# A change to a kernel

A Trainium2 kernel in Tile. Each change is traced through the code before it is run; then its result is given, and at the end why.

## The inputs

From the reference program:

~~~python
D_MODEL = 1024
BATCH = 1
SEQ = 512
DEPTH = 1
MEM_LEN = 256
MLA_HEADS = 8
QK_NOPE = 64
QK_ROPE = 32
V_HEAD = 64
Q_LORA = 256
KV_LORA = 256
ROPE_THETA = 10000.0
Q_BLOCK = 128
S5_GROUP_CH = 16
S5_WIDTH = 512
S5_GROUPS = S5_WIDTH // S5_GROUP_CH
S5_STATE = 64
DT_MIN = 1e-3
DT_MAX = 1e-1
XATTN_HEADS = 4
XATTN_HEAD_DIM = 128
N_EXPERTS = 64
TOP_K = 8
N_EXPERT_GROUPS = 8
TOPK_GROUPS = 4
EXPERT_FF = 256
SHARED_FF = 256
ROUTED_SCALE = 2.5
MOE_BLOCK = 128
LN_EPS = 1e-5
RMS_EPS = 1e-6
DEEPNORM_ALPHA = (2.0 * DEPTH) ** 0.25
DEEPNORM_BETA = (8.0 * DEPTH) ** -0.25
IN_SIZES = (Q_LORA, KV_LORA, QK_ROPE, S5_WIDTH, D_MODEL, D_MODEL)
IN_WIDTH = sum(IN_SIZES)
IN_OFFSETS = tuple(int(v) for v in np.cumsum(IN_SIZES)[:-1])
kernel_name = "hybrid_mla_s5_gated_deepnorm_moe"
_first_inputs = setup_inputs
_narrow_inputs = setup_inputs
~~~

The reference program's inputs, by name, type and shape:

~~~text
x: float32 [1, 512, 1024]
mem: float32 [1, 256, 1024]
positions: int32 [1, 512]
w_in: float32 [1, 1024, 3104]
q_norm_g: float32 [1, 256]
kv_norm_g: float32 [1, 256]
w_uq: float32 [1, 256, 768]
w_ukv: float32 [1, 256, 1024]
w_mla_o: float32 [1, 512, 1024]
s5_a_re: float32 [1, 32, 64]
s5_a_im: float32 [1, 32, 64]
s5_log_dt: float32 [1, 32]
s5_b_re: float32 [1, 32, 64, 16]
s5_b_im: float32 [1, 32, 64, 16]
s5_c_re: float32 [1, 32, 16, 64]
s5_c_im: float32 [1, 32, 16, 64]
s5_d: float32 [1, 512]
w_s5_glu: float32 [1, 512, 2048]
w_out: float32 [1, 1024, 1024]
ln1_g: float32 [1, 1024]
ln1_b: float32 [1, 1024]
mem_ln_g: float32 [1, 1024]
mem_ln_b: float32 [1, 1024]
w_xq: float32 [1, 1024, 512]
w_xkv: float32 [1, 1024, 1024]
w_xo: float32 [1, 512, 1024]
ln2_g: float32 [1, 1024]
ln2_b: float32 [1, 1024]
w_router: float32 [1, 1024, 64]
router_bias: float32 [1, 64]
w_exp_gu: float32 [1, 64, 1024, 512]
w_exp_down: float32 [1, 64, 256, 1024]
w_sh_gu: float32 [1, 1024, 512]
w_sh_down: float32 [1, 256, 1024]
ln3_g: float32 [1, 1024]
ln3_b: float32 [1, 1024]
~~~

## The kernel

This version passes the check below. Parts that the changes do not touch are left out, as marked.

~~~python
import math
from contextlib import ExitStack
import numpy as np
import concourse.bass as bass
from concourse import mybir
from concourse._compat import with_exitstack
from concourse.masks import make_identity
F32 = mybir.dt.float32
F32R = mybir.dt.float32r
F16 = mybir.dt.float16
BF16 = mybir.dt.bfloat16
I32 = mybir.dt.int32
AF = mybir.ActivationFunctionType
OP = mybir.AluOpType
AX = mybir.AxisListType
PSUM = bass.MemoryType.PSUM
DRAM = bass.MemoryType.DRAM
P = 128
T = 512
NT = T // P
D = 1024
KD = D // P
MEM = 256
NMT = MEM // P
HEADS = 8
NOPE = 64
ROPE = 32
VH = 64
QL = 256
KVL = 256
S5W = 512
GI = 16
STEP = 4
CHUNKS = T // STEP
NI = 8
NJ = CHUNKS // NI
XH = 4
NE = 64
NG = 8
TOPK = 8
FF = 256
ALPHA = 2.0 ** 0.25
LN_EPS = 1e-5
RMS_EPS = 1e-6
ROUTED = 2.5
BIG = 1.0e30
OOB = 8192
LAG = 3
WQ = (1, 3)
PRB = 4
GLS = (2, 6, 10, 14, 20, 24, 28, 31)
CAP = 96
O_Q = 0
O_KV = 256
O_KR = 512
O_U = 544
O_GA = 1056
O_GB = 2080
TWO_PI = 2.0 * math.pi
PI_A = 6.28125
PI_B = math.floor((TWO_PI - PI_A) * 2.0 ** 21) / 2.0 ** 21
PI_C = TWO_PI - PI_A - PI_B
MAGIC = 12582912.0
LN2_A = 0.693359375
LN2_B = math.log(2.0) - LN2_A
PI_MAX = 3.1415925
DBG = None
AHEAD = 1500
AH = 4
AD = 4
NX = 4
GX = 3
DROT = ["en", "wraw", "gx", "wraw"]
UPS = (2, 1, 1, 1, 5, 1)
DNS = (0, 2)
AG = 4
NA = 3
MAN = {mybir.EngineType.PE, mybir.EngineType.Activation, mybir.EngineType.DVE}
GB = 55
LASTN = 2
CUT3 = 736
PXB = 4
TPOS = {"end": ((0,0),(0,1),(1,0),(1,1))}
LNP = ("GG","GG","VG","VV")
YAN = {62: 6, 63: 2}
TCK = dict(schedule_with_timeline_sim=True)
@with_exitstack
def layer(ctx, tc, x, mem, positions, w_in, q_norm_g, kv_norm_g, w_uq, w_ukv, w_mla_o,
# ... lines 89 to 92 left out
    V, S, G, PE = nc.vector, nc.scalar, nc.gpsimd, nc.tensor
    def dump(name, ap):
        if DBG is not None and name in DBG:
            nc.sync.dma_start(DBG[name], ap.bitcast(F32) if ap.dtype == F32R else ap)
    const = ctx.enter_context(tc.tile_pool(name="const", bufs=1))
    ring = ctx.enter_context(tc.tile_pool(name="ring", bufs=1))
    keep = ctx.enter_context(tc.tile_pool(name="keep", bufs=1))
    psum = ctx.enter_context(tc.tile_pool(name="psum", bufs=1, space=PSUM))
    dram = ctx.enter_context(tc.tile_pool(name="scratch", bufs=1, space=DRAM))
    def acc(name):
        return psum.tile([P, 512], F32, tag="acc", bufs=3, name=name)
    def fill(name):
        return psum.tile([P, 512], F32, tag="fill", bufs=1, name=name)
    def four(name):
        return [(acc if i < 3 else fill)(f"{name}{i}") for i in range(4)]
    def aux(name):
        return psum.tile([P, 512], F32, tag="aux", bufs=2, name=name)
    def trp(name):
        return psum.tile([P, 512], F32, tag="tr", bufs=2, name=name)
    def load(src, name, shape, place=None, eng=None):
        pool, tag, bufs = place or (ring, "wraw", 2)
        t = pool.tile([P, 2048], F32, tag=tag, bufs=bufs, name=name)
        a, b = shape
        v = t[:, :a * b].rearrange("p (a b) -> p a b", a=a)
        (eng or nc.sync).dma_start(v, src)
        return v
    def hilo(name, shape, place=None):
        a, b = shape
        pool, bufs = place or (ring, 2)
        h = pool.tile([P, 2048], F32R, tag="whi", bufs=bufs, name=name + "h")
        l = pool.tile([P, 2048], F32R, tag="wlo", bufs=bufs, name=name + "l")
        return tuple(z[:, :a * b].rearrange("p (a b) -> p a b", a=a) for z in (h, l))
    def split(h, l, src, eng=None):
        a = S.copy(h, src)
        b = (eng or V).tensor_tensor(l, src, h.bitcast(F32), OP.subtract)
        return a.ins, b.ins
    def weight(src, name, shape, place=None, eng=None, ahead=True):
        r = load(src, name + "r", shape)
        h, l = hilo(name, shape, place)
        with tc.high_priority(offset=AHEAD if ahead else 0):
            split(h, l, r, eng)
        return h, l
    def project(units, outs, lhs, rhs):
        n = sum(z[0].shape[1] for z in units)
        k0 = 0
        for u in units:
            kn = u[0].shape[1]
            for i, o in enumerate(outs):
                for k in range(kn):
                    lh, ll = lhs(i, k0 + k, u[0][:, k], u[1][:, k])
                    rh, rl = rhs(i, k0 + k, u[0][:, k], u[1][:, k])
                    mm3(o, lh, ll, rh, rl, k0 + k == 0, k0 + k == n - 1)
            k0 += kn
    def cols_of(m):
        return slice(m * P, (m + 1) * P)
    def by_weight(i, k, h, l):
        return h[:, cols_of(i)], l[:, cols_of(i)]
    def whole(i, k, h, l):
        return h, l
    def mm3(o, lh, ll, rh, rl, start, stop):
        PE.matmul(o, lh, rh, start=start, stop=False)
        PE.matmul(o, lh, rl, start=False, stop=False)
        PE.matmul(o, ll, rh, start=False, stop=stop)
    def rsqrt(name, v, eps, c=1.0):
        n = v.shape[1]
        w = const.tile([P, 4, 4], F32, tag="rsq", bufs=4, name=name)
# ... lines 159 to 172 left out
    ident = const.tile([P, P], F32, name="ident")
    make_identity(nc, ident)
    one1 = const.tile([1, P], F32, name="one1")
    G.memset(one1, 1.0)
    mix_stack = ExitStack()
    xin = mix_stack.enter_context(tc.tile_pool(name="xin", bufs=1))
# ... lines 179 to 181 left out
    for t in range(NT):
        a = xin.tile([P, D], F32, name=f"x{t}")
# ... lines 184 to 188 left out
    xh = keep.tile([P, KD, T], F32R, tag="big", bufs=2, name="xh")
    xl = keep.tile([P, KD, T], F32R, tag="big", bufs=2, name="xl")
# ... lines 191 to 198 left out
    def w_cols(c0, name, eng=None):
        return [weight(w_inv[:, 4 * q:4 * q + 4, c0:c0 + 512], f"{name}{q}", (4, 512), None, eng) for q in range(2)]
    c2_stack, cf_stack, cq_stack = ExitStack(), ExitStack(), ExitStack()
    c2p = c2_stack.enter_context(tc.tile_pool(name="c2p", bufs=1, side="right"))
    cfp = cf_stack.enter_context(tc.tile_pool(name="cfp", bufs=1, side="right"))
    mla = cq_stack.enter_context(tc.tile_pool(name="mla", bufs=1))
    identb = mla.tile([P, P], BF16, name="identb")
    V.tensor_copy(identb, ident)
    causal = mla.tile([P, P], BF16, name="causal")
# ... lines 208 to 210 left out
    def c2(name, dt=F32):
        return c2p.tile([P, T], dt, tag="c2", bufs=16, name=name)
    rows = cfp.tile([P, 512], F32, tag="m2", bufs=3, name="rows")[:20, :P]
    r0 = 0
    COL = {}
# ... lines 216 to 222 left out
    cols = const.tile([P, 20], F32, name="cols")
    V.tensor_copy(cols, tp[:, :20])
    def col(nm, k):
        return cols[:, COL[nm] + k:COL[nm] + k + 1]
    cf = cfp.tile([P, 4, T], F32, name="cf")
# ... lines 228 to 232 left out
    ssq = const.tile([P, NT, 2], F32, name="ssq")
    pls = four("pl")
    project(wq, pls, lambda i, k, h, l: (xh[:, k, cols_of(i)], xl[:, k, cols_of(i)]), whole)
    for t in range(NT):
        pl = pls[t]
        c = cfp.tile([P, 512], F32, tag="m2", bufs=3, name=f"lat{t}")
# ... lines 239 to 241 left out
        ms = const.tile([P, 2], F32, tag="ms", bufs=2, name=f"ms{t}")
# ... lines 243 to 253 left out
    s5 = s5k.enter_context(tc.tile_pool(name="s5", bufs=1))
    ujs = s5.tile([P, 2 * GI, STEP, 16], F32, tag="uy", name="ujs")
    wu = w_cols(O_U, "wu")
    def reduce_angle(ang, k, turn):
        V.tensor_scalar(k, ang, 1.0 / TWO_PI, turn, OP.mult, OP.add)
        V.tensor_scalar(k, k, MAGIC, None, OP.add)
        V.tensor_scalar(k, k, MAGIC, None, OP.subtract)
        for c in (PI_A, PI_B, PI_C):
            V.scalar_tensor_tensor(ang, k, -c, ang, OP.mult, OP.add)
    nat = s5.tile([P, 4, P], F32, tag="fac", name="nat")[:GI]
    nc.sync.dma_start(nat[:, 0, :], s5_a_re[0].rearrange("(a b) p -> a (b p)", b=2))
    nc.sync.dma_start(nat[:, 1, :], s5_a_im[0].rearrange("(a b) p -> a (b p)", b=2))
    ldt = s5.tile([GI, 2], F32, name="ldt")
# ... lines 267 to 272 left out
    sp = s5.tile([P, 16, GI], F32, name="sp")
    A_R, A_I, DT, MAG, TH, SN, CSN, KK, DEN, NR, T1, T2, CO_R, CO_I = range(14)
    def q(i):
        return sp[:, i, :]
    V.tensor_copy(sp[:, 0:3, :], tp[:, 0:3 * GI].rearrange("p (a b) -> p a b", a=3))
    def expo(v, r, k, p):
        V.tensor_scalar(r, v, -104.0, 89.0, OP.max, OP.min)
        V.tensor_scalar(k, r, 1.0 / math.log(2.0), MAGIC, OP.mult, OP.add)
        V.tensor_scalar(k, k, MAGIC, None, OP.subtract)
# ... lines 282 to 294 left out
    for dst, turn in ((SN, 0.0), (CSN, 0.25)):
        V.tensor_tensor(q(TH), q(A_I), q(DT), OP.mult)
        reduce_angle(q(TH), q(KK), turn)
        V.tensor_scalar(q(TH), q(TH), turn * TWO_PI, PI_MAX, OP.add, OP.min)
        V.tensor_scalar(q(TH), q(TH), -PI_MAX, None, OP.max)
        S.activation(q(dst), q(TH), AF.Sin)
    pw = s5.tile([P, 2, STEP + 1, GI], F32, name="pw")
# ... lines 302 to 318 left out
    tmpc = s5.tile([P, 4 * GI * 2], F32, name="tmpc")
# ... lines 320 to 336 left out
    ap = s5.tile([P, 2, NI + 1, GI], F32, name="ap")
# ... lines 338 to 342 left out
    api = s5.tile([P, 2, 2, GI], F32, name="api")
# ... lines 344 to 346 left out
    braw = s5.tile([P, 2, GI, 16], F32, tag="p2", bufs=1, name="braw")
    nc.sync.dma_start(braw[:, 0], s5_b_re[0].rearrange("(a b) p h -> (b p) a h", b=2))
    nc.sync.dma_start(braw[:, 1], s5_b_im[0].rearrange("(a b) p h -> (b p) a h", b=2))
    tmp3 = s5.tile([P, GI * 16], F32, name="tmp3")
    bb = s5.tile([P, 2, GI, 16], F32, name="bb")
# ... lines 352 to 357 left out
    cst = s5.tile([P, 2, GI, 16], F32, name="cst")
    for c, src in ((0, s5_c_re), (1, s5_c_im)):
        cn = s5.tile([P, 4, 2, 64], F32, tag="tpz", name=f"cn{c}")
# ... lines 361 to 370 left out
    dsb = s5.tile([P, 2 * GI * 16], F32, tag="p2", bufs=1, name="dsb")
    nc.sync.dma_start(dsb[:, :], s5_d[0:1, :].to_broadcast([P, 512]))
    dmask = s5.tile([P, 16], F32, name="dmask")
# ... lines 374 to 379 left out
    U = s5.tile([P, GI, NI, NJ], F32, name="U")
# ... lines 381 to 387 left out
    inv_row = cfp.tile([P, 512], F32, tag="m2", bufs=3, name="inv_row")[:1, :P]
# ... lines 389 to 393 left out
    trn_row = cfp.tile([P, 512], F32, tag="m2", bufs=3, name="trn_row")[:1, :P]
    G.memset(trn_row, 0.0)
    G.memset(trn_row[:, 64:96], 0.25)
    rc = const.tile([P, 2], F32, name="rope_cols")
# ... lines 398 to 401 left out
    cs = mla.tile([P, T], F32, name="cs")
    posi = cfp.tile([P, T], I32, tag="m2", bufs=3, name="posi")
    ang = cfp.tile([P, T], F32, tag="m2", bufs=3, name="ang")
# ... lines 405 to 410 left out
    ph = const.tile([P, 1], F32, name="phase")
    V.tensor_scalar(ph, rc[:, 1:2], TWO_PI, None, OP.mult)
    V.tensor_scalar(ang[h64], ang[h64], ph[h64], PI_MAX, OP.add, OP.min)
    V.tensor_scalar(ang[h64], ang[h64], -PI_MAX, None, OP.max)
    S.activation(cs[h64], ang[h64], AF.Sin)
    dump("cs", cs[h64])
    krr = load(w_inv[:, :, O_KR:O_KR + ROPE], "krr", (KD, ROPE))
    krw = ring.tile([P, 2048], F32R, tag="whi", bufs=2, name="krw")[:, :KD * P].rearrange("p (a b) -> p a b", a=KD)
    split(krw[:, :, 64:96], krw[:, :, 0:32], krr)
    for a, b in ((96, 80), (112, 64), (32, 16), (48, 0)):
        V.tensor_copy(krw[:, :, a:a + 16], krw[:, :, b:b + 16].bitcast(F32))
    pk = aux("pk")
    for k in range(KD):
        PE.matmul(pk, krw[:, k, :], xh[:, k, :], start=(k == 0), stop=False)
        PE.matmul(pk, krw[:, k, :], xl[:, k, :], start=False, stop=(k == KD - 1))
    kr = mla.tile([P, T], F32, name="kr")
    kr2 = cfp.tile([P, T], F32, tag="m2", bufs=3, name="kr2")
# ... lines 428 to 434 left out
    QG = GI // 4
    halves = [slice(0, 64), slice(64, 128)]
    tmp4 = tmp3
    bd = s5.tile([P, 2, QG, 2, STEP, 16], F32, name="bd")
    G.memset(bd, 0.0)
    tzs = [s5.tile([P, 2, STEP, QG, 16], F32, name=f"tz{Q}") for Q in range(4)]
    im01 = s5.tile([P, 2, 2, QG, P], F32, tag="uy", name="im01")
    ims = [im01[:, 0], im01[:, 1]] + [s5.tile([P, 2, QG, P], F32, name=f"im{Q}") for Q in (2, 3)]
    vv = s5.tile([P, 2, GI, NI + 1, NJ], F32, name="vv")
# ... lines 444 to 446 left out
    def factors(Q, p0, a, sign, name, E):
        qs = slice(Q * QG, (Q + 1) * QG)
        w = s5.tile([P, 2, QG, STEP, 16], F32, tag="fac", name=name)
# ... lines 450 to 460 left out
    for Q in range(4):
# ... lines 462 to 466 left out
        for c in range(2):
# ... lines 468 to 470 left out
            (S.copy if c else V.tensor_copy)(ims[Q][:, c], tp.rearrange("p (a b) -> p a b", a=4))
        pkc = aux(f"pkc{Q}")
        kc = pkc[:, :QG * 16].rearrange("p (g h) -> p g h", h=16)
        for g in range(QG):
# ... lines 475 to 477 left out
        ks = s5.tile([P, QG, 16], F32, tag="ks", bufs=2, name=f"ks{Q}")
# ... lines 479 to 489 left out
        for c in range(2):
            pv = aux(f"pv{Q}{c}")
            for k in range(QG):
                PE.matmul(pv[:, k * P:(k + 1) * P], ims[Q][:, c, k, :], U[:, Q * QG + k].rearrange("p i j -> p (i j)"),
                          start=True, stop=True)
            (S.copy if c else V.tensor_copy)(vv[:, c, qs, 1:NI + 1, :], pv.rearrange("p (a i j) -> p a i j", a=4, i=NI))
    tpz = s5.tile([P, 1024], F32, tag="tpz", name="tpz")
    zz = s5.tile([P, 2, GI, NJ], F32, name="zz")
# ... lines 498 to 517 left out
    ys = s5.tile([P, STEP, 2 * GI, 16], F32, tag="uy", name="ys")
# ... lines 519 to 526 left out
    for Q in (3, 0, 1, 2):
        qs = slice(Q * QG, (Q + 1) * QG)
        E = G if Q == 3 else V
# ... lines 530 to 539 left out
    for Q in range(4):
        py = aux(f"py{Q}")
        for k in range(QG):
            o = py[:, k * P:(k + 1) * P]
# ... lines 544 to 550 left out
    def gates():
        sg = []
        for i, c0 in enumerate((O_GA, O_GA + 512, O_GB, O_GB + 512)):
            wg = w_cols(c0, f"wg{i}", G if i in (0,3) else V)
            pg = four(f"pg{i}_")
            project(wg, pg, by_weight, lambda m, k, h, l: (xh[:, k, :], xl[:, k, :]))
            for m in range(4):
                g = c2(f"sg{i}{m}")
                S.activation(g, pg[m], AF.Sigmoid)
                sg.append(g)
        return sg
    sg = gates()
    yT = keep.tile([P, 2, 4, T], F32R, tag="big", bufs=2, name="yT")
# ... lines 564 to 574 left out
    att = at_stack.enter_context(tc.tile_pool(name="att", bufs=1))
    cT = att.tile([P, 2, 4, T], F32R, name="cT")
# ... lines 577 to 580 left out
    r2 = r2_stack.enter_context(tc.tile_pool(name="ring2", bufs=1, side="right"))
# ... lines 582 to 593 left out
    vt = att.tile([P, NT, HEADS * VH], F32, name="vt")
    def value(t):
        pv = acc(f"pvv{t}")
        for k in range(2):
            a, b = (z[:, 1, k].rearrange("p h c -> p (h c)") for z in (kvh, kvl))
            mm3(pv, cT[:, 0, 2 + k, t * P:(t + 1) * P], cT[:, 1, 2 + k, t * P:(t + 1) * P], a, b, k == 0, k == 1)
        S.copy(vt[:, t, :], pv)
    qT, kT = {}, {}
    def query(h):
        pq = acc(f"pq{h}")
        for k in range(2):
            mm3(pq, uh[:, k, h, :], ul[:, k, h, :], cT[:, 0, k, :], cT[:, 1, k, :], k == 0, k == 1)
        a = att.tile([P, T], F32, tag="qh", bufs=5, name=f"qh{h}")
        S.copy(a[0:64], pq[0:64])
        V.tensor_tensor(a[h64], pq[h64], cs[h64], OP.mult)
        qT[h] = a
    def key(h):
        pk = acc(f"pkn{h}")
        for k in range(2):
            a, b = (z[:, 0, k, h:h + 2, :].rearrange("p h c -> p (h c)") for z in (kvh, kvl))
            mm3(pk, a, b, cT[:, 0, 2 + k, :], cT[:, 1, 2 + k, :], k == 0, k == 1)
        for j in range(2):
            a = att.tile([P, T], F32, tag="kh", bufs=5, name=f"kh{h + j}")
            S.copy(a[0:64], pk[j * 64:j * 64 + 64])
            G.tensor_copy(a[h64], kr[h64])
            kT[h + j] = a
    def softmax(pool, name, ps, n, scale, pr):
        st = const.tile([P, 4], F32, tag="sm", bufs=6, name=name)
        V.tensor_reduce(st[:, 0:1], ps, AX.X, OP.max)
        V.tensor_scalar(st[:, 1:2], st[:, 0:1], -scale, None, OP.mult)
        marks[name[:4]] = S.activation(pr, ps, AF.Exp, bias=st[:, 1:2], scale=scale, accum_out=st[:, 2:3]).ins
        V.reciprocal(st[:, 3:4], st[:, 2:3])
        V.tensor_scalar(pr, pr, st[:, 3:4], None, OP.mult)
    aT = keep.tile([P, 2, 4, T], F32R, tag="big", bufs=2, name="aT")
    prs, pts, pos = {}, {}, {}
    def scores(h, qb):
        n = (qb + 1) * P
        ps = acc(f"ps{h}{qb}")
        PE.matmul(ps[:, :n], qT[h][:, qb * P:(qb + 1) * P], kT[h][:, :n], start=True, stop=False)
        PE.matmul(ps[:, n - P:n], identb, causal, start=False, stop=True)
        pr = att.tile([P, T], F32, tag="pr", bufs=PRB, name=f"pr{h}{qb}")
        softmax(att, f"sm{h}{qb}", ps[:, :n], n, 96.0 ** -0.5, pr[:, :n])
        prs[h, qb] = pr
    def turn_probs(h, qb):
        n = (qb + 1) * P
        if qb == 0:
            pts[h] = att.tile([P, NT, NT, P], F32, tag="pt", bufs=2, name=f"pt{h}")
        pr = prs.pop((h, qb))
        tp = trp(f"prT{h}{qb}")
        for kb in range(qb + 1):
            PE.transpose(tp[:, kb * P:(kb + 1) * P], pr[:, kb * P:(kb + 1) * P], ident)
        (S.copy if qb % 2 else V.tensor_copy)(pts[h][:, qb, 0:qb + 1, :], tp[:, :n].rearrange("p (a b) -> p a b", b=P))
    def mixed(h):
        hp, j = h // 2, h % 2
        if j == 0:
            pos[hp] = aux(f"po{hp}")
        pt = pts.pop(h)
        for kb in range(NT):
            PE.matmul(pos[hp][j * 64:j * 64 + 64, kb * P:], vt[:, kb, h * VH:(h + 1) * VH], pt[:, kb:, kb, :],
                      start=(kb == 0), stop=(kb == NT - 1))
        if j == 1:
            split(aT[:, 0, hp], aT[:, 1, hp], pos[hp])
    w_g = w_s5_glu[0].rearrange("(k p) n -> p k n", p=P)
    def glu_weight(mg, val):
        c0 = (0 if val else D) + mg * 512
        return weight(w_g[:, :, c0:c0 + 512], f"wg{val}{mg}", (4, 512), (r2, 1))
    def glu(wg, mg, m, val):
        M = 4 * mg + m
        pg = (fill if val else acc)(f"pgl{val}{M}")
        for k in range(4):
            mm3(pg, wg[0][:, k, cols_of(m)], wg[1][:, k, cols_of(m)], yT[:, 0, k], yT[:, 1, k], k == 0, k == 3)
        if val:
            V.tensor_tensor(sg[8 + M], pg, sg[8 + M], OP.mult)
        else:
            sgl = att.tile([P, T], F32, tag="sgl", bufs=2, name=f"sgl{M}")
            S.activation(sgl, pg, AF.Sigmoid)
            G.tensor_tensor(sg[8 + M], sg[8 + M], sgl, OP.mult)
    zero = mla.tile([P, P], F32, name="zero")
    G.memset(zero, 0.0)
    ysum = [dram.tile([T, D], F32, name=f"ysum{i}") for i in range(NA)]
# ... lines 674 to 676 left out
    with tc.manual_schedule(engines={mybir.EngineType.PE}):
# ... lines 678 to 693 left out
        for i in range(len(steps) + LAG + 1):
            if i < len(steps):
                scores(*steps[i])
                hp, r = i // 8 + 1, i % 8
                if hp < HEADS // 2 and r in (1, 3, 5):
                    (key if r == 5 else query)(2 * hp + (r == 3))
                if i in GLS:
                    glu(wg, n // 4, n % 4, 1)
                    n += 1
                    if n == 4:
                        wg = glu_weight(1, 1)
            if i >= LAG and i - LAG < len(steps):
                turn_probs(*steps[i - LAG])
            d = i - LAG - 1
            if d >= 0 and d % 4 == 3:
                mixed(d // 4)
    r2_stack.close()
# ... lines 711 to 713 left out
    xrp = ctx.enter_context(tc.tile_pool(name="xrp", bufs=1))
    def ybuf(name):
        return xrp.tile([P, D], F32, tag="y", bufs=4, name=name)
    post = po_stack.enter_context(tc.tile_pool(name="post", bufs=1))
    xa_stack = ExitStack()
    xap = xa_stack.enter_context(tc.tile_pool(name="xap", bufs=1))
# ... lines 720 to 724 left out
    def residual(w_list, kn, lh, ll, name, scale):
        for nh in range(2):
            w = w_list(nh)
            pr = four(f"{name}{nh}")
            project(w, pr, lambda t, k, h, l: (lh(k, t), ll(k, t)), whole)
            for t in range(NT):
                V.scalar_tensor_tensor(xr[t][:, nh * 512:(nh + 1) * 512], xr[t][:, nh * 512:(nh + 1) * 512], scale, pr[t],
                                       OP.mult, OP.add)
    def normalize(a, name, apply=True):
        st = const.tile([P, 2, 6], F32, tag="bn", bufs=4, name=name + "s")
        mv = const.tile([P, 2], F32, tag="mv", bufs=4, name=name + "m")
        for j in range(2):
            V.bn_stats(st[:, j, :], a[:, j * 512:(j + 1) * 512])
        V.bn_aggr(mv, st.rearrange("p a b -> p (a b)"))
        r = rsqrt(name, mv[:, 1:2], LN_EPS)
        if not apply:
            return mv[:, 0:1], r
        nb = const.tile([P, 1], F32, tag="nb", bufs=4, name=name + "b")
        V.scalar_tensor_tensor(nb, mv[:, 0:1], -1.0, r, OP.mult, OP.mult)
        S.activation(a, a, AF.Identity, scale=r, bias=nb)
    def transposed(a, name, g, b, h, l, pool):
        for q in range(2):
            tp = trp(f"{name}T{q}")
            tf = pool.tile([P, 4, P], F32, tag="tf", bufs=2, name=f"{name}f{q}")
            for k in range(4):
                kk = 4 * q + k
                PE.transpose(tp[:, k * P:(k + 1) * P], a[:, kk * P:(kk + 1) * P], ident)
            for k in range(4):
                kk = 4 * q + k
                S.activation(tf[:, k, :], tp[:, k * P:(k + 1) * P], AF.Identity, scale=col(g, kk), bias=col(b, kk))
            V.tensor_copy(h[:, 4 * q:4 * q + 4, :], tf)
            V.tensor_tensor(l[:, 4 * q:4 * q + 4, :], tf, h[:, 4 * q:4 * q + 4, :].bitcast(F32), OP.subtract)
    def affine(E, a, m, r, g, b, name):
        if E is V:
            V.scalar_tensor_tensor(a, a, m, g, OP.subtract, OP.mult)
            return V.scalar_tensor_tensor(a, a, r, b, OP.mult, OP.add).ins
        nb = const.tile([P, 1], F32, tag="nb", bufs=4, name=name + "b")
        V.scalar_tensor_tensor(nb, m, -1.0, r, OP.mult, OP.mult)
        S.activation(a, a, AF.Identity, scale=r, bias=nb)
        G.tensor_tensor(a, a, g, OP.mult)
        return G.tensor_tensor(a, a, b, OP.add).ins
# ... lines 766 to 781 left out
    def affine_rows(g, b, scale, name, pool):
        o = []
        for i, src in enumerate((g, b)):
            t = pool.tile([P, D], F32, tag="gb", bufs=2, name=f"{name}{i}")
            nc.sync.dma_start(t, src[0:1, :].to_broadcast([P, D]))
            if scale != 1.0:
                G.tensor_scalar(t, t, scale, None, OP.mult)
            o.append(t)
        return o
    w_o = w_mla_o[0].rearrange("(k p) n -> p k n", p=P)
    mh, ml = [], []
    for mg in range(2):
        wa = weight(w_o[:, :, mg * 512:(mg + 1) * 512], f"wo{mg}", (4, 512))
        for m in range(4):
            M = 4 * mg + m
# ... lines 797 to 801 left out
            mx = xap.tile([P, T], F32, tag="qx", bufs=4, name=f"mx{M}")
# ... lines 803 to 807 left out
    mmT = xap.tile([P, 2, KD, MEM], F32R, tag="mmT", name="mmT")
    for t in range(NMT):
        a = post.tile([P, D], F32, tag="gb", bufs=2, name=f"mem{t}")
# ... lines 811 to 818 left out
    ering = ctx.enter_context(tc.tile_pool(name="ering", bufs=1, side="right"))
    x1h = keep.tile([P, KD, T], F32R, tag="big", bufs=2, name="x1h")
    x1l = keep.tile([P, KD, T], F32R, tag="big", bufs=2, name="x1l")
# ... lines 822 to 827 left out
    def gx_half(name):
        return plc.tile([P, 4, 512], F32, tag="gx", bufs=GX, name=name)
    def fetch_gu(e, eng=nc.sync):
        w_gu = w_exp_gu[0, e].rearrange("(p k) n -> p k n", k=KD)
        if e < 2:
            g = [gx_half(f"eg{e}z{z}") for z in range(2)]
        else:
            pool, tag = ((ering, "ew"), (ering, "ew"), (keep, "big"), (keep, "big"))[(e - 2) % 4]
            a = pool.tile([P, KD, 512], F32R, tag=tag, bufs=2, name=f"eg{e}").bitcast(F32)
            g = [a[:, 4 * z:4 * z + 4] for z in range(2)]
        for z in range(2):
            eng.dma_start(g[z], w_gu[:, 4 * z:4 * z + 4, :])
        rgu[e] = g
    def fetch_d(e, eng=nc.sync):
        src = w_exp_down[0, e].rearrange("(p k) n -> p k n", k=2)
        pl = DROT[e % len(DROT)]
        if pl == "gx":
            v = gx_half(f"ed{e}").rearrange("p a b -> p (a b)").rearrange("p (a b) -> p a b", a=2)
            eng.dma_start(v, src)
            rd[e] = v
        else:
            rd[e] = load(src, f"ed{e}", (2, 1024), (ering, "en", 1) if pl == "en" else None, eng)
    fetch_d(0)
    w_kv = w_xkv[0].rearrange("(k p) n -> p k n", p=P)
    def w_half(src, n0, name, eng=None, ahead=True):
        return [weight(src[:, 4 * q:4 * q + 4, n0:n0 + 512], f"{name}{q}", (4, 512), None, eng, ahead)
                for q in range(2)]
    kx = xap.tile([P, XH, MEM], F32, name="kx")
    vx = xap.tile([P, NMT, 512], F32, name="vx")
# ... lines 857 to 869 left out
    def q_head(m):
        pq = acc(f"pxq{m}")
        for k in range(KD):
            mm3(pq, w[k // 4][0][:, k % 4, cols_of(m)], w[k // 4][1][:, k % 4, cols_of(m)], x1h[:, k, :], x1l[:, k, :],
                k == 0, k == KD - 1)
        a = xap.tile([P, T], F32, tag="qx", bufs=4, name=f"qx{m}")
        S.copy(a, pq)
        qx.append(a)
    ohl = xap.tile([P, 2, XH, T], F32R, tag="mmT", name="ohl")
    oh, ol = ([ohl[:, z, m] for m in range(XH)] for z in range(2))
    psx, prx, ptx = {}, {}, {}
    def x_scores(m):
        for tt in range(2):
            ps = psx[m, tt] = (fill if m == 3 and tt else acc)(f"pxs{m}{tt}")
            for j in range(2):
                t = 2 * tt + j
                PE.matmul(ps[:, j * MEM:(j + 1) * MEM], qx[m][:, cols_of(t)], kx[:, m, :], start=True, stop=True)
            for j in range(2):
                pr = prx[m, 2 * tt + j] = xap.tile([P, MEM], F32, tag="prx", bufs=PXB, name=f"prx{m}{2 * tt + j}")
                softmax(post, f"smx{m}{2 * tt + j}", ps[:, j * MEM:(j + 1) * MEM], MEM, 128.0 ** -0.5, pr)
    def x_turn(m):
        pt = ptx[m] = xap.tile([P, NMT, T], F32, tag="ptx", bufs=2, name=f"ptx{m}")
        for tt in range(2):
            tp = trp(f"pxT{m}{tt}")
            for j in range(2):
                pr = prx.pop((m, 2 * tt + j))
                for b in range(NMT):
                    PE.transpose(tp[:, (2 * b + j) * P:(2 * b + j + 1) * P], pr[:, b * P:(b + 1) * P], ident)
            (S.copy if tt else V.tensor_copy)(pt[:, :, 2 * tt * P:(2 * tt + 2) * P],
                                              tp.rearrange("p (b j) -> p b j", b=NMT))
    def x_mixed(m):
        po = aux(f"pxo{m}")
        for b in range(NMT):
            PE.matmul(po, vx[:, b, cols_of(m)], ptx[m][:, b, :], start=(b == 0), stop=(b == NMT - 1))
        split(oh[m], ol[m], po)
# ... lines 905 to 917 left out
    BATCH = 8
    def onehot(posn, name, c=CAP):
        oh_ = plc.tile([P, NT, P], F16, tag="onehot", bufs=4, name=name)[:, :, :c]
        V.tensor_tensor(oh_, iota[:, :c].unsqueeze(1).to_broadcast([P, NT, c]), posn.to_broadcast([P, NT, c]),
                        OP.is_equal)
        return oh_
    def place_of(pi_, j, e, oh_=None, a=0, b=5):
        if oh_ is None:
            oh_ = onehot(posh[:, :, e:e + 1], f"oneh{e}")
        for t in range(NT):
            m = PE.matmul(pi_[:CAP, 5 * j + a:5 * j + b], oh_[:, t, :], vals[:, t, e, a:b], start=(t == 0),
                          stop=(t == NT - 1))
        return m.ins
    def placed(pi_, n, io, wo, name, c=CAP):
        pv = pi_[:c, 0:5 * n].rearrange("p (e c) -> p e c", c=5)
        f = plc.tile([P, 8, 5], F32, tag="fi", bufs=2, name=name)[:c, :n]
        if io is not None:
            V.tensor_copy(f[:, :, 0:2], pv[:, :, 0:2])
            marks["idx"] = V.scalar_tensor_tensor(io, f[:, :, 0], float(T), f[:, :, 1], OP.add, OP.add).ins
        if wo is not None:
            V.tensor_copy(f[:, :, 2:5], pv[:, :, 2:5])
            V.scalar_tensor_tensor(wo, f[:, :, 4], 1.0 / 2048, f[:, :, 3], OP.mult, OP.add)
            V.scalar_tensor_tensor(wo, wo, 1.0 / 2048, f[:, :, 2], OP.mult, OP.add)
    def gather(xg, ix):
        return G.indirect_dma_start(out=xg, out_offset=None, in_=x2d[:, :],
                                    in_offset=bass.IndirectOffsetOnAxis(ap=ix, axis=0), bounds_check=T - 1,
                                    oob_is_err=False).ins
    def halves_of(e, z, eng=None, after=None):
        h, l = hilo(f"eg{e}{z}", (4, 512))
        for j in range(2):
            with tc.issue_after(after[j]) if after else ExitStack():
                split(h[:, 2 * j:2 * j + 2], l[:, 2 * j:2 * j + 2], rgu[e][z][:, 2 * j:2 * j + 2], eng)
        wsp[e, z] = h, l
    def turn(e):
        xg = xgs[e % NX]
        h, l = (moe.tile([P, KD, CAP], F32R, tag=f"xg{z}", bufs=2, name=f"xg{z}{e}") for z in "hl")
        for z in range(2):
            tp = trp(f"xgT{e}{z}")
            for k in range(4):
                m_ = PE.transpose(tp[:, k * CAP:(k + 1) * CAP], xg[:CAP, 4 * z + k::KD], ident[:CAP, :CAP])
            split(h[:, 4 * z:4 * z + 4, :], l[:, 4 * z:4 * z + 4, :],
                  tp[:, 0:4 * CAP].rearrange("p (a b) -> p a b", a=4))
        xgt[e] = h, l
        return m_.ins
    def gate_up(e, z):
        if z == 0:
            pgus[e] = (acc if e % 2 else fill)(f"pgu{e}")
        (h, l), (wh, wl) = xgt[e], wsp.pop((e, z))
        for k in range(4):
            kq = 4 * z + k
            mm3(pgus[e][:CAP], h[:, kq, :], l[:, kq, :], wh[:, k, :], wl[:, k, :], kq == 0, kq == KD - 1)
    def gated(p, name, c=CAP):
        h = moe.tile([P, FF], F32, tag="h", bufs=2, name=f"h{name}")[:c]
        S.activation(h, p[:c, 0:FF], AF.Silu)
        V.tensor_tensor(h, p[:c, FF:], h, OP.mult)
        return h
    def turned(h, name, c=CAP):
        tp = trp(f"hT{name}")
        for k in range(2):
            PE.transpose(tp[:, k * c:(k + 1) * c], h[:, k::2], ident[:c, :c])
        hT_ = moe.tile([P, 2, P], F32, tag="hT", bufs=2, name=f"hT{name}")[:, :, :c]
        S.copy(hT_, tp[:, 0:2 * c].rearrange("p (a b) -> p a b", a=2))
        return hT_
    def scatter(y, ix, ya):
        marks["scatter"] = G.indirect_dma_start(out=ya[:, :], out_offset=bass.IndirectOffsetOnAxis(ap=ix, axis=0),
                             in_=y, in_offset=None, bounds_check=T - 1, oob_is_err=False, compute_op=OP.add).ins
    def half_down(y, hT_, wd, w, nh, name):
        c = y.shape[0]
        po = acc(f"pd{name}{nh}")[:c]
        for k in range(2):
            PE.matmul(po, hT_[:, k, :], wd[:, k], start=(k == 0), stop=(k == 1))
        o = y[:, nh * 512:(nh + 1) * 512]
        if nh:
            S.activation(o, po, AF.Copy, scale=w)
        else:
            V.tensor_scalar(o, po, w, None, OP.mult)
    def down(hT_, wd, e):
        y = ybuf(f"y{e}")[:CAP]
        for nh in range(2):
            half_down(y, hT_, wd[:, :, nh * 512:(nh + 1) * 512], ws[:, e:e + 1], nh, e)
        scatter(y, idx[:, e:e + 1], ysum[e % NA if e < NE - LASTN else 0])
    def past():
        n_over = nc.values_load(over[0:1, 0:1], min_val=0, max_val=4 * NE)
        with tc.For_i(0, n_over, 1):
            sm_ = lambda name, shape, dt=F32: moe.tile([P] + shape, dt, tag="o" + name, bufs=1, name="o" + name)
# ... lines 1003 to 1017 left out
            pcol = sm_("pcol", [NT, 1], F16)
            V.tensor_scalar(pcol[:, :, 0], posh[:, :, bass.ds(e, 1)].rearrange("p t o -> p (t o)"), offs, None,
                            OP.subtract)
            vcol = sm_("vcol", [NT, 5], F16)
            V.tensor_copy(vcol, vals[:, :, bass.ds(e, 1), :].rearrange("p t o c -> p t (o c)"))
            oh_ = onehot(pcol, "oneo", P)
            po = trp("oidx")
            for t in range(NT):
                PE.matmul(po[:, 0:5], oh_[:, t, :], vcol[:, t, :], start=(t == 0), stop=(t == NT - 1))
            ix, wo = sm_("ix", [1], I32), sm_("wo", [1])
            placed(po, 1, ix, wo, "fo", P)
            xg = ybuf("oxg")
            V.memset(xg, 0.0)
# ... lines 1031 to 1062 left out
    for q_ in range(2):
        r = load(w_sg[:, 4 * q_:4 * q_ + 4, :], f"wsg{q_}", (4, 512))
        z = ering.tile([P, KD, 512], F32R, tag="ew", bufs=2, name=f"wsgu{q_}")
# ... lines 1066 to 1070 left out
    wrr = post.tile([P, KD, NE], F32, tag="tf", bufs=2, name="wrr")
    G.dma_start(wrr, w_router[0].rearrange("(k p) e -> p k e", p=P))
    wrt = post.tile([P, KD, P], F32R, name="wrt")
    split(wrt[:, :, 0:NE], wrt[:, :, NE:2 * NE], wrr)
    x2h = keep.tile([P, KD, T], F32R, tag="big", bufs=2, name="x2h")
    x2l = keep.tile([P, KD, T], F32R, tag="big", bufs=2, name="x2l")
    x2d = dram.tile([T, D], F32, name="x2d")
    g2, b2 = affine_rows(ln2_g, ln2_b, 1.0, "ln2", post)
    pxr = {}
    def attended(t, nh, k0=0, k1=XH):
        if k0 == 0:
            pxr[t, nh] = (fill if t == 1 and nh else acc)(f"pxr{t}{nh}")
        po = pxr[t, nh]
        for k in range(k0, k1):
            mm3(po, oh[k][:, cols_of(t)], ol[k][:, cols_of(t)], wx[nh][0][:, k], wx[nh][1][:, k], k == 0, k == XH - 1)
        if k1 == XH:
            o = xr[t][:, nh * 512:(nh + 1) * 512]
            with tc.issue_after(marks["rsqrt"]) if t else ExitStack():
                V.scalar_tensor_tensor(o, o, ALPHA, po, OP.mult, OP.add, accum_out=st2[:, t, nh:nh + 1])
    st2 = post.tile([P, NT, 5], F32, name="st2")
    def second_norm(t):
        a = xr[t]
        s0, s1, mn, qs, m = (st2[:, t, i:i + 1] for i in range(5))
        V.tensor_scalar(mn, s0, s1, -1.0 / D, OP.add, OP.mult)
        sq = xap.tile([P, D], F32, tag="ptx", bufs=2, name=f"sq{t}")
        S.activation(sq, a, AF.Square, bias=mn, accum_out=qs)
        r = rsqrt(f"x2_{t}", qs, LN_EPS, 1.0 / D)
        V.tensor_scalar(m, mn, -1.0, None, OP.mult)
        for z in range(2):
            zs = slice(z * 512, (z + 1) * 512)
            marks[LNE[t][z]] = affine(LNE[t][z], a[:, zs], m, r, g2[:, zs], b2[:, zs], f"x2_{t}{z}")
        nc.sync.dma_start(x2d[cols_of(t), :], a)
    def second_turn(t, z):
        tp = trp(f"x2_{t}T{z}")
        for k in range(4):
            PE.transpose(tp[:, cols_of(k)], xr[t][:, cols_of(4 * z + k)], ident)
        marks["h"] = split(x2h[:, 4 * z:4 * z + 4, cols_of(t)], x2l[:, 4 * z:4 * z + 4, cols_of(t)],
                           tp.rearrange("p (a b) -> p a b", a=4))[0]
    def logits(z):
        zs = slice(z * 256, (z + 1) * 256)
        for k in range(KD):
            PE.matmul(plog[:, zs], wrt[:, k, :], x2h[:, k, zs], start=(k == 0), stop=False)
            PE.matmul(plog[:, zs], wrt[:, k, :], x2l[:, k, zs], start=False, stop=(k == KD - 1))
    sh_gu = [(z, k0, m) for z in range(2) for k0 in (0, 4) for m in range(4)]
    def shared_up(n):
        for _ in range(n):
            z, k0, m = sh_gu.pop(0)
            zs = slice(z * 256, (z + 1) * 256)
            for k in range(4):
                h, l = (y[:, k, cols_of(m)] for y in wsg[k0 // 4])
                mm3(pg[m][:, zs], h, l, x2h[:, k0 + k, zs], x2l[:, k0 + k, zs], k0 + k == 0, k0 + k == KD - 1)
    sh_d = [(t, nh) for t in range(NT) for nh in range(2)]
    def shared_down(n):
        for _ in range(n):
            t, nh = sh_d.pop(0)
            po = acc(f"psd{t}{nh}")
            for k in range(2):
                PE.matmul(po, shT[:, k, cols_of(t)], wdr[:, k, nh * 512:(nh + 1) * 512], start=(k == 0), stop=(k == 1))
            o = xr[t][:, nh * 512:(nh + 1) * 512]
            V.scalar_tensor_tensor(o, o, ALPHA, po, OP.mult, OP.add)
            if nh == 1:
                nc.sync.dma_start(ysum[0][cols_of(t), :], xr[t])
    LNE = [[(G, V)[c == "V"] for c in w] for w in LNP]
    with tc.manual_schedule(engines={mybir.EngineType.PE}):
        attended(0, 0, 0, 2)
        attended(0, 1, 0, 2)
        x_turn(2)
        x_mixed(2)
        x_turn(3)
        attended(0, 0, 2, 3)
        attended(0, 1, 2, 3)
        x_mixed(3)
        attended(1, 0, 0, 3)
        attended(1, 1, 0, 3)
        for t in range(NT):
            for nh in range(2):
                if t < 2:
                    attended(t, nh, 3, XH)
                    continue
                attended(t, nh, 0, 2)
                for z in TPOS.get((t, nh), ()):
                    second_turn(*z)
                attended(t, nh, 2, XH)
            second_norm(t)
        xa_stack.close()
        plc = ctx.enter_context(tc.tile_pool(name="plc", bufs=1, side="right"))
        fetch_gu(0)
        fetch_d(1)
        sel_stack = ExitStack()
        rt = sel_stack.enter_context(tc.tile_pool(name="rt", bufs=1, side="right"))
        def r4(name, n=NE, dt=F32):
            return rt.tile([P, NT, n], dt, name=name)
        bias = rt.tile([P, NE], F32, name="bias")
        nc.sync.dma_start(bias, router_bias[0:1, :].to_broadcast([P, NE]))
        with tc.issue_after(marks[G]):
            tri = rt.tile([P, P], BF16, name="tri")
            G.memset(tri, 0.0)
            G.affine_select(out=tri, in_=tri, compare_op=OP.is_ge, fill=1.0, base=0, pattern=[[-1, P]], channel_multiplier=1)
            ones = rt.tile([P, P], BF16, name="ones")
            G.memset(ones, 1.0)
            ii = rt.tile([P, NE], F32, name="ii")
            G.tensor_tensor(ii, ident[:, 0:64], ident[:, 64:128], OP.add)
            iota = plc.tile([P, P], F16, name="iota")
            G.iota(iota, [[1, P]], base=1, channel_multiplier=0, allow_small_or_imprecise_dtypes=True)
            vals = plc.tile([P, NT, NE, 5], F16, name="vals")
            G.iota(vals[:, :, :, 0], [[0, NT], [0, NE]], base=0, channel_multiplier=1, allow_small_or_imprecise_dtypes=True)
            for t in range(NT):
                G.memset(vals[:, t, :, 1], float(P * t - T))
            ebk = plc.tile([P, NE], F32, name="ebk")
            G.iota(ebk, [[-1, NE]], base=NE, channel_multiplier=0, allow_small_or_imprecise_dtypes=True)
        for z in TPOS["end"]:
            second_turn(*z)
        pg = four("psg")
        plog = aux("plog")
        logits(0)
        shared_up(UPS[0])
        second_turn(2, 0)
        second_turn(2, 1)
        shared_up(UPS[1])
        second_turn(3, 0)
        second_turn(3, 1)
        shared_up(UPS[2])
        logits(1)
        warm = rt.tile([1, 1], F32, name="warm")
        with tc.issue_after(marks["h"]):
            marks["warm"] = S.activation(warm, ident[0:1, 0:1], AF.Sigmoid).ins
        lg = post.tile([P, T], F32, tag="tf", bufs=2, name="lg")
        marks["lg"] = S.copy(lg, plog).ins
        shared_up(UPS[3])
        ps = aux("plogT")
        for t in range(NT):
            PE.matmul(ps[:, t * NE:(t + 1) * NE], lg[:, cols_of(t)], ii, start=True, stop=True)
        po_stack.close()
        xgp = ctx.enter_context(tc.tile_pool(name="xgp", bufs=1))
        xgs = []
        for i in range(NX):
            a = xgp.tile([P, D], F32, name=f"xg{i}")
            G.memset(a, 0.0)
            xgs.append(a)
        shT = xgp.tile([P, 2, 512], F32, name="shT")
        sc = r4("sc")
        marks["sc"] = S.activation(sc, ps[:, :NT * NE].rearrange("p (t e) -> p t e", t=NT), AF.Sigmoid).ins
        sel = r4("sel")
        V.tensor_tensor(sel, sc, bias.unsqueeze(1).to_broadcast([P, NT, NE]), OP.add)
        dump("sel", sel)
        sg8 = sel.rearrange("p t (g c) -> p (t g) c", c=8)
        gsc = r4("gsc", NG)
        g1, g2, g3 = (rt.tile([P, NT * NG, 4], F32, name=f"two{i}") for i in range(3))
        V.tensor_tensor(g1, sg8[:, :, 0:4], sg8[:, :, 4:8], OP.max)
        V.tensor_tensor(g2, sg8[:, :, 0:4], sg8[:, :, 4:8], OP.min)
        for n in (2, 1):
            a, b = g1[:, :, 0:n], g1[:, :, n:2 * n]
            V.tensor_tensor(g3[:, :, 0:n], a, b, OP.min)
            V.tensor_tensor(g2[:, :, 0:n], g2[:, :, 0:n], g2[:, :, n:2 * n], OP.max)
            V.tensor_tensor(g2[:, :, 0:n], g2[:, :, 0:n], g3[:, :, 0:n], OP.max)
            V.tensor_tensor(a, a, b, OP.max)
        V.tensor_tensor(gsc.rearrange("p t g -> p (t g)").unsqueeze(2), g1[:, :, 0:1], g2[:, :, 0:1], OP.add)
        top = r4("top", 8)
        grep = r4("grep", NG)
        for t in range(NT):
            V.max(top[:, t, :], gsc[:, t, :])
        V.memset(top[:, :, 4:8], 4.0 * BIG)
        for t in range(NT):
            V.match_replace(grep[:, t, :], top[:, t, :], gsc[:, t, :], -3.0 * BIG)
        gneg = r4("gneg", NG)
        V.tensor_scalar(gneg, grep, -2.0 * BIG, -2.0 * BIG, OP.is_ge, OP.mult)
        gnb = gneg.rearrange("p t g -> p (t g)").unsqueeze(2).to_broadcast([P, NT * NG, 8])
        V.tensor_tensor(sg8, sg8, gnb, OP.add)
        rep_ = r4("rep")
        for t in range(NT):
            V.max(top[:, t, :], sel[:, t, :])
            V.match_replace(rep_[:, t, :], top[:, t, :], sel[:, t, :], -4.0 * BIG)
        msk = r4("msk", dt=BF16)
        V.tensor_scalar(msk, rep_, -3.0 * BIG, None, OP.is_lt)
        shared_up(UPS[4])
        pp = aux("ppos")
        for t in range(NT):
            o = pp[:, t * NE:(t + 1) * NE]
            for u in range(t):
                PE.matmul(o, ones, msk[:, u, :], start=(u == 0), stop=False)
            PE.matmul(o, tri, msk[:, t, :], start=(t == 0), stop=True)
        pc = aux("pcnt")
        for t in range(NT):
            PE.matmul(pc[:, :NE], ones, msk[:, t, :], start=(t == 0), stop=(t == NT - 1))
        posh = plc.tile([P, NT, NE], F16, name="posh")
        V.scalar_tensor_tensor(posh, pp[:, :NT * NE].rearrange("p (t e) -> p t e", t=NT), 1.0, msk, OP.add, OP.mult)
        idx = plc.tile([P, NE], I32, name="idx")[:CAP]
        ws = plc.tile([P, NE], F32, name="ws")[:CAP]
        ohs = [onehot(posh[:, :, e:e + 1], f"oneh{e}") for e in range(4)]
        shared_up(UPS[5])
        pi_ = aux("pidxs0")
        for e in range(4):
            place_of(pi_, e, e, ohs[e], 0, 2)
        placed(pi_, 4, idx[:, 0:4], None, "fis0")
        for e in range(AH):
            marks["gather"] = gather(xgs[e][:CAP], idx[:, e:e + 1])
        shared_up(len(sh_gu))
        for m in range(2):
            S.activation(shT[:, m, :], pg[m], AF.Silu)
            with tc.issue_after(marks["idx"]):
                V.tensor_tensor(shT[:, m, :], pg[2 + m], shT[:, m, :], OP.mult)
        halves_of(0, 0, V, (marks["warm"], marks["lg"]))
        halves_of(0, 1, G, (marks["sc"], marks["sc"]))
        fetch_gu(1)
        with tc.issue_after(marks["gather"]):
            for e in range(2, AG + 1):
                fetch_gu(e, G)
            for e in range(2, AD):
                fetch_d(e, nc.sync)
        with tc.issue_after(marks["idx"]):
            wgt = r4("wgt")
            V.tensor_tensor(wgt, sc, msk, OP.mult)
            wsum = rt.tile([P, NT], F32, name="wsum")
            V.tensor_reduce(wsum, wgt, AX.X, OP.add)
            V.reciprocal(wsum, wsum)
            V.tensor_scalar(wsum, wsum, ROUTED, None, OP.mult)
            V.tensor_tensor(wgt, wgt, wsum.unsqueeze(2).to_broadcast([P, NT, NE]), OP.mult)
            for i in range(3):
                V.tensor_copy(vals[:, :, :, 2 + i], wgt)
                if i < 2:
                    V.tensor_tensor(wgt, wgt, vals[:, :, :, 2 + i], OP.subtract)
                    V.tensor_scalar(wgt, wgt, 2048.0, None, OP.mult)
            cnt = plc.tile([P, NE], F32, name="cnt")
            S.copy(cnt, pc[:, :NE])
            rem = plc.tile([P, NE], F32, name="rem")
            V.tensor_scalar(rem, cnt, -float(CAP), 0.0, OP.add, OP.max)
            nblk = rt.tile([P, 4, NE], F32, name="nblk")
            for i in range(4):
                V.tensor_scalar(nblk[:, i], rem, P * i + 0.5, None, OP.is_gt)
            nsum = rt.tile([P, 1], F32, name="nsum")
            V.tensor_reduce(nsum, nblk.rearrange("p a e -> p (a e)"), AX.X, OP.add)
            over = plc.tile([P, 1], I32, name="over")
            V.tensor_copy(over, nsum)
        sel_stack.close()
        moe = ctx.enter_context(tc.tile_pool(name="moe", bufs=1))
        shared_down(DNS[0])
        turn(0)
        shared_down(DNS[1])
        pi_ = aux("pidxw0")
        for e in range(4):
            place_of(pi_, e, e, ohs[e], 2, 5)
        placed(pi_, 4, None, ws[:, 0:4], "fiw0")
        pi_ = aux("pidxs4")
        for e in range(4):
            place_of(pi_, e, e + 4)
        placed(pi_, 4, idx[:, 4:8], ws[:, 4:8], "fis4")
    hs = {}
    ya, early = [], []
    with tc.manual_schedule(engines=MAN):
        for e in range(NE):
            if 0 < e < NE - AG:
                fetch_gu(e + AG)
            if e + AD < NE:
                fetch_d(e + AD)
            if e + AH < NE:
                gather(xgs[(e + AH) % NX][:CAP], idx[:, e + AH:e + AH + 1])
            gate_up(e, 0)
            if e:
                hts[e - 1] = turned(hs.pop(e - 1), e - 1)
            if e + 1 < NE:
                halves_of(e + 1, 0)
            gate_up(e, 1)
            if e + 1 < NE:
                turn(e + 1)
            hs[e] = gated(pgus.pop(e), e)
            if e == 0:
                shared_down(len(sh_d))
            if e + 1 < NE:
                halves_of(e + 1, 1)
            if e:
                down(hts.pop(e - 1), rd.pop(e - 1), e - 1)
            b0, j = e - e % BATCH + BATCH, e % BATCH
            if b0 < NE and j < BATCH // 2:
                if j == 0:
                    pi_ = aux(f"pidx{e}")
                for z in (2 * j, 2 * j + 1):
                    place_of(pi_, z, b0 + z)
                if j == BATCH // 2 - 1:
                    placed(pi_, BATCH, idx[:, b0:b0 + BATCH], ws[:, b0:b0 + BATCH], f"fi{e}")
            if e == NE - 2:
                for i, name in enumerate("21"):
                    a = keep.tile([P, KD, T], F32R, tag="big", bufs=2, name=f"ya{name}").bitcast(F32)
                    ya.append(a.rearrange("p a b -> p (a b)").rearrange("p (t d) -> p t d", t=NT))
                    early += [(i, t) for t in range(NT)]
            for _ in range(YAN.get(e, 0)):
                i, t = early.pop(0)
                with tc.issue_after(marks["scatter"]):
                    G.dma_start(ya[i][:, t], ysum[2 - i][cols_of(t), :])
            if e == GB:
                grow = gx_half("grow")[0:1].rearrange("p a b -> p (a b)")
                nc.sync.dma_start(grow[:, 0:D], ln3_g)
                nc.sync.dma_start(grow[:, D:], ln3_b)
                gb3 = gx_half("gb3").rearrange("p a b -> p (a b)")
            if GB < e <= GB + 4:
                z = e - GB - 1
                po = aux(f"pgb{z}")
                PE.matmul(po, one1, grow[:, z * 512:(z + 1) * 512], start=True, stop=True)
                S.copy(gb3[:, z * 512:(z + 1) * 512], po)
        e = NE - 1
        down(turned(hs.pop(e), e), rd.pop(e), e)
    for t in range(NT):
        V.tensor_tensor(ya[0][:, t], ya[0][:, t], ya[1][:, t], OP.add)
    ga, ba = (gb3[:, z * D:(z + 1) * D] for z in range(2))
    past()
    yb = []
    for t in range(NT):
        yb.append(ybuf(f"yb{t}"))
        nc.sync.dma_start(yb[t], ysum[0][t * P:(t + 1) * P, :])
    st = const.tile([P, NT, 4], F32, name="st3")
    sq = ring.tile([P, 2048], F32, tag="wraw", bufs=2, name="sq3")
    for t in range(NT):
        y = yb[t]
        sm, mn, qs, mp = (st[:, t, i:i + 1] for i in range(4))
        V.scalar_tensor_tensor(y, y, 1.0, ya[0][:, t], OP.mult, OP.add, accum_out=sm)
        V.tensor_scalar(mn, sm, -1.0 / D, None, OP.mult)
        V.tensor_scalar(mp, sm, 1.0 / D, None, OP.mult)
        S.activation(sq[:, 0:D], y, AF.Square, bias=mn, accum_out=qs)
        r = rsqrt(f"ln3_{t}", qs, LN_EPS, 1.0 / D)
        for E, z in ((V, slice(0, CUT3)), (G, slice(CUT3, D))):
            affine(E, y[:, z], mp, r, ga[:, z], ba[:, z], f"ln3_{t}")
        nc.sync.dma_start(out[0, t * P:(t + 1) * P, :], y)
_INS = ["x", "mem", "positions", "w_in", "q_norm_g", "kv_norm_g", "w_uq", "w_ukv", "w_mla_o", "s5_a_re", "s5_a_im",
        "s5_log_dt", "s5_b_re", "s5_b_im", "s5_c_re", "s5_c_im", "s5_d", "w_s5_glu", "w_out", "ln1_g", "ln1_b",
        "mem_ln_g", "mem_ln_b", "w_xq", "w_xkv", "w_xo", "ln2_g", "ln2_b", "w_router", "router_bias", "w_exp_gu",
        "w_exp_down", "w_sh_gu", "w_sh_down", "ln3_g", "ln3_b"]
def kernel(**inputs):
    import concourse.bacc as bacc
    import concourse.tile as tile
    from concourse.bass_utils import run_bass_kernel_spmd
    nc = bacc.Bacc("TRN2", target_bir_lowering=False, num_devices=1)
    arrays, args = {}, []
    for name in _INS:
        a = np.ascontiguousarray(inputs[name])
        arrays[f"in_{name}_dram"] = a
        args.append(nc.dram_tensor(f"in_{name}_dram", a.shape, mybir.dt.from_np(a.dtype), kind="ExternalInput").ap())
    args.append(nc.dram_tensor("out_0_dram", (1, T, D), F32, kind="ExternalOutput").ap())
    with tile.TileContext(nc, **TCK) as tc:
        layer(tc, *args)
    r = run_bass_kernel_spmd(nc, [arrays], core_ids=[0])
    return r.results[0]["out_0_dram"]
~~~

## The check

Each version is built for the chip and then run in the instruction-level simulator with its race detector on. The run must end, and the outputs must be finite and agree with the reference within bounds. A version can fail by a data race, a semaphore race, a deadlock, NaN or inf, wrong values, a read of memory that it has not written, or a refusal by the build. The simulator fills memory that was never written with NaN and refuses most reads of bytes that still belong to an earlier tile. Tile gives a tile its slot at its first write; tiles of one tag take their slots in the order in which the code first writes them, while other ready work may be reordered; a deadlock over slots is found when the kernel is built.

## Change 1, to the kernel above

~~~diff
--- before.py
+++ after.py
@@ -1314,7 +1314,7 @@
         for e in range(4):
             place_of(pi_, e, e + 4)
         placed(pi_, 4, idx[:, 4:8], ws[:, 4:8], "fis4")
-    hs = {}
+    hs, ohn = {}, {}
     ya, early = [], []
     with tc.manual_schedule(engines=MAN):
         for e in range(NE):
@@ -1330,6 +1330,10 @@
             if e + 1 < NE:
                 halves_of(e + 1, 0)
             gate_up(e, 1)
+            for z in sorted(ohn):
+                place_of(pi_, z, b0 + z, ohn.pop(z))
+                if z == BATCH - 1:
+                    placed(pi_, BATCH, idx[:, b0:b0 + BATCH], ws[:, b0:b0 + BATCH], f"fi{e}")
             if e + 1 < NE:
                 turn(e + 1)
             hs[e] = gated(pgus.pop(e), e)
@@ -1340,13 +1344,11 @@
             if e:
                 down(hts.pop(e - 1), rd.pop(e - 1), e - 1)
             b0, j = e - e % BATCH + BATCH, e % BATCH
+            if b0 < NE and j == 0:
+                pi_ = aux(f"pidx{e}")
             if b0 < NE and j < BATCH // 2:
-                if j == 0:
-                    pi_ = aux(f"pidx{e}")
                 for z in (2 * j, 2 * j + 1):
-                    place_of(pi_, z, b0 + z)
-                if j == BATCH // 2 - 1:
-                    placed(pi_, BATCH, idx[:, b0:b0 + BATCH], ws[:, b0:b0 + BATCH], f"fi{e}")
+                    ohn[z] = onehot(posh[:, :, b0 + z:b0 + z + 1], f"oneh{b0 + z}")
             if e == NE - 2:
                 for i, name in enumerate("21"):
                     a = keep.tile([P, KD, T], F32R, tag="big", bufs=2, name=f"ya{name}").bitcast(F32)
~~~

### Trace

1. Hunks in order.
 - `hs, ohn = {}, {}` adds a Python dict, with no device effect.
 - After `gate_up(e, 1)`, a new loop pops one-hots from `ohn`, issues `place_of` matmuls into `pi_` (PSUM tag `aux`, 2 banks) and, at z = 7, calls `placed`. That writes `idx[:, b0:b0+8]` and `ws[:, b0:b0+8]`.
 - At the tail of an iteration, `pi_ = aux(...)` stays at j == 0. The matmuls and `placed` are gone, and `ohn[z] = onehot(...)` (tag `onehot`, 4 slots, F16) takes their place.

2. Names first. At the new loop in iteration e, which `b0` applies? `b0, j = e - e % BATCH + BATCH, e % BATCH` comes later in the body, so the previous iteration's value holds. One-hots are made at e = 0..3 and used at e = 1..4, where the carried `b0` is 8 throughout. At e = 0 `ohn` is empty, so `b0` is not read. `sorted(ohn)` builds a list, so popping inside the loop is safe. The names hold.

3. One-hot slots. e = 0 makes oneh8 and oneh9, and iteration 1 consumes them before its tail makes oneh10 and oneh11. At most two are pending out of 4 slots. The earlier `ohs` and the four of `place_of(pi_, e, e + 4)` have their last readers before the loop. DVE and PE are in manual order: each one-hot is written in the preceding tail and its matmul comes later, so no cycle forms. Shape `[P, NT, CAP]` as lhsT against `vals[:, t, e, 0:5]` is the same operand pair as before, both F16.

4. PSUM. `pidx0` is created at e = 0 and first written at e = 1. Other `aux` tiles in the loop are `pgb{z}` at e = 56..59. The last pidx is e = 48 (b0 = 56), finished at e = 52; at e = 56 `b0` is 64 and the guard stops it. Within the bank, each expert's four matmuls run to `stop` before the next `start`. The PSUM page of the Trainium skill says a `first_mm` clears bits and leaves data, so finished columns keep their values. No accumulation is broken.

5. When is `idx[:, 8:16]` written, and when is it first read? The writer is `placed(pi_, BATCH, idx[:, b0:b0 + BATCH], ...)`.
 - Before the change: e = 3 has j = 3, so the tail of iteration 3 writes columns 8..15.
 - After: the tail of e = 3 only makes oneh14 and oneh15. z = 7 is reached in iteration 4, after `gate_up(4, 1)`.
 - Reader: near the top of iteration 4, `if e + AH < NE: gather(xgs[(e + AH) % NX][:CAP], idx[:, e + AH:e + AH + 1])` with AH = 4 reads `idx[:, 8:9]`.
 The read therefore comes before the write in program order.

6. Could something else have filled column 8? The printed writers of `idx` are `idx[:, 0:4]` (fis0), `idx[:, 4:8]` (fis4) and the loop's `placed`. `idx = plc.tile([P, NE], I32, name="idx")[:CAP]` has no memset. Could Tile reverse the pair? Its dependencies follow the access history in code order, so gather then `placed` becomes write-after-read: the write waits for the gather. Pool is outside `MAN`, but that freedom to reorder does not override the recorded dependency. Column 8 is unwritten on every schedule.

7. Does the miss repeat? Iteration 5 gathers column 9, already written in iteration 4, so 9..15 are fine. Iteration 12 gathers column 16 while the next batch's `placed` lies later in iteration 12. The same happens for columns 24, 32, 40, 48 and 56: one expert in each of seven batches.

8. What does the gather see? Offsets of 96 partitions from bytes `idx` never wrote. They are either simulator fill or remains of tiles whose right-side space `plc` reuses. Such words, if out of range, would be skipped under `bounds_check=T - 1, oob_is_err=False`, leaving expert 4's rows in `xgs[0]`, which turn(8) would then use: finite wrong values. That effect lies behind the read itself, which is of unwritten or leftover bytes.

9. Hang check. `placed` at e = 4 waits for gather 8, which needs `xgs[0]` released by turn(4), issued in iteration 3. No loop of waits. `ws` column 8 is first read by down(8) in iteration 9, long after iteration 4, and the scatter's use of `idx` column 8 is there too.

10. Weighing: slots, banks, names and `ws` hold, while the index column for the first expert of each batch is read one write too early, on every schedule. The expected first failure is the gather in iteration 4 reading `idx[:, 8:9]` unwritten. Wrong values rank behind it, arising only if that read is let through.

Verdict before the run: it reads memory that it has not written, or goes out of bounds (chance of passing: 3 in 100).

### Result

The version read memory that it had not written, or went out of bounds.

~~~text
RuntimeError: Attempt to read data for sbuf tensor idx_4566 (id: 458) accessed memory that's potentially conflicting with
  - wg11h_2388 (line 122, id: 210)
~~~

## Trying a fix

Step 5 found this fault. The message's `idx_4566` (id 458) is the offset tile read by the gather before `placed` fills its column; `wg11h_2388` (id 210, line 122) is the earlier owner of those bytes, a `hilo` tile likely of the closed `r2` pool.

~~~diff
--- before.py
+++ after.py
@@ -1323,6 +1323,4 @@
             if e + AD < NE:
                 fetch_d(e + AD)
-            if e + AH < NE:
-                gather(xgs[(e + AH) % NX][:CAP], idx[:, e + AH:e + AH + 1])
             gate_up(e, 0)
             if e:
@@ -1335,4 +1333,6 @@
                 if z == BATCH - 1:
                     placed(pi_, BATCH, idx[:, b0:b0 + BATCH], ws[:, b0:b0 + BATCH], f"fi{e}")
+            if e + AH < NE:
+                gather(xgs[(e + AH) % NX][:CAP], idx[:, e + AH:e + AH + 1])
             if e + 1 < NE:
                 turn(e + 1)
~~~

In iterations 4, 12 and so on to 52, `placed` now precedes the gather of that batch's first column, so Tile records the read after the write. `xgs[e % NX]` was released by `turn(e)` one iteration earlier, and `turn(e + 4)` is three iterations away. No tile or slot is added. The remaining risk is a fault in the deferred matmuls or Pool ordering that the first stop hid; it looks small. Chance of passing: 90 in 100.

The patched version passed the check.

The run confirms that reading `idx` after `placed` removes the fault and that the deferred matmuls hid no second one; the patched version was not run on a chip. The patch cures the fault and keeps the deferred placing matmuls, but puts every in-loop gather later in its iteration's code, though only seven need it. Running the placing loop ahead of the gather would also order them. Two printed calls give the name `wg11h`: `w_cols` in `gates`, whose tiles lie in `ring`, and `glu_weight(1, 1)`, whose tiles lie in `r2`. `ring` stays open, while `r2_stack.close()` frees `r2` on the right side, where `plc` lies, so the `r2` tile is the owner that fits.

## Why change 1 failed

The rule is that a column's write must precede its read in program order, because Tile takes its dependencies from the access history in code order; it comes from the code and the message. Before the change, `placed` stood at the tail of e = 3, one iteration ahead of the gather that first needs the new batch.

By the code, a chip would be harmed: stale words serve as row indices, and those beyond `T - 1` are skipped, leaving expert 4's rows in `xgs[0]` (not run).

The trace in hindsight. Step 5 decided it. Step 7's count of seven batches, columns 8, 16, 24, 32, 40, 48 and 56, holds on recount. Step 8 left open fill or leftovers; the message settles leftovers. Step 6 leans on Tile keeping dependencies in code order, which both results agree with. The patched version passed, so steps 3 and 4, which cleared slots and banks, met no contradiction. It does not test the wait in step 9, of `placed` on gather 8, because the patch turns that pair around.

To carry over. When a producer in a software-pipelined loop is delayed by one iteration, recount the last trip of each batch against the earliest prefetching reader, here the gather that runs `AH` = 4 experts ahead, and not only against the later readers.
